# A change to a kernel

A Trainium2 kernel in Tile for eight cores. Each change is traced through the code before it is run; then its result is given, and at the end why.

## The inputs

From the reference program:

~~~python
D_MODEL = 1024
BATCH = 1
SEQ = 1024
DEPTH = 1
DEC_BATCH = 1
DEC_SEQ = 2048
PAST_LEN = 128
D_MIX = 2 * D_MODEL
D_FOURIER = D_MIX // 4
N_FGROUPS = 8
F_GROUP = D_FOURIER // N_FGROUPS
D_SSM = D_MIX - D_FOURIER
HEAD_DIM = 64
N_HEADS = D_SSM // HEAD_DIM
N_BC_GROUPS = 4
HEADS_PER_GROUP = N_HEADS // N_BC_GROUPS
D_STATE = 128
D_CONV = 5
CONV_PAD = D_CONV // 2
CONV_DIM = D_SSM + 2 * N_BC_GROUPS * D_STATE
CHUNK = 128
D_PLE = 256
D_IN_PROJ = 2 * D_FOURIER + D_SSM + CONV_DIM + 2 * N_HEADS
EPS = 1e-6
kernel_name = 'hybrid_fnet_ssd_bidir_encoder'
_drawn_inputs = setup_float32
def setup_float32(seed: int = 0) -> dict:
    key = jax.random.key(0)
    ks = jax.random.split(key, 20)
    nrm = jax.random.normal
    return {
        'x_prompt': nrm(ks[0], (BATCH, SEQ, D_MODEL), jnp.float32),
        'x_sample': nrm(ks[1], (DEC_BATCH, DEC_SEQ, D_MODEL), jnp.float32),
        'p_prompt': nrm(ks[2], (DEPTH, BATCH, SEQ, D_PLE), jnp.float32),
        'p_sample': nrm(ks[3], (DEPTH, DEC_BATCH, DEC_SEQ, D_PLE), jnp.float32),
        'norm_w': 1.0 + 0.02 * nrm(ks[4], (DEPTH, D_MODEL), jnp.float32),
        'w_in': nrm(ks[5], (DEPTH, D_MODEL, D_IN_PROJ), jnp.float32) * D_MODEL ** -0.5,
        'w_fmix': nrm(ks[6], (DEPTH, N_FGROUPS, F_GROUP, F_GROUP), jnp.float32) * F_GROUP ** -0.5,
        'conv_w': nrm(ks[7], (DEPTH, D_CONV, CONV_DIM), jnp.float32) * D_CONV ** -0.5,
        'conv_b': 0.02 * nrm(ks[8], (DEPTH, CONV_DIM), jnp.float32),
        'a_log_f': jnp.log(jax.random.uniform(ks[9], (DEPTH, N_HEADS), jnp.float32, 1.0, 16.0)),
        'a_log_b': jnp.log(jax.random.uniform(ks[10], (DEPTH, N_HEADS), jnp.float32, 1.0, 16.0)),
        'dt_bias_f': _dt_bias(ks[11]),
        'dt_bias_b': _dt_bias(ks[12]),
        'd_skip': 1.0 + 0.1 * nrm(ks[13], (DEPTH, N_HEADS), jnp.float32),
        'ssd_norm_w': 1.0 + 0.02 * nrm(ks[14], (DEPTH, D_SSM), jnp.float32),
        'w_out': nrm(ks[15], (DEPTH, D_MIX, D_MODEL), jnp.float32) * D_MIX ** -0.5,
        'w_ple_in': nrm(ks[16], (DEPTH, D_PLE, D_MODEL), jnp.float32) * D_PLE ** -0.5,
        'w_ple_gate': nrm(ks[17], (DEPTH, D_MODEL, D_MODEL), jnp.float32) * D_MODEL ** -0.5,
        'final_norm_w': 1.0 + 0.02 * nrm(ks[18], (D_MODEL,), jnp.float32),
    }
def setup_float32(seed=0):
    import zlib
    import numpy as np
    out = dict(_drawn_inputs(seed))
    spreads = {}
    factors = {'norm_w': 3.143,
     'conv_b': 9.105,
     'ssd_norm_w': 16.015,
     'final_norm_w': 8.399,
     'd_skip': 8.0}
    for name, (base, spread) in spreads.items():
        noise = np.random.default_rng([zlib.crc32(name.encode()), seed]).standard_normal(out[name].shape)
        drawn = base * np.exp(spread * noise) if base else spread * noise
        out[name] = __import__('jax').numpy.asarray(drawn.astype(out[name].dtype))
    for name, factor in factors.items():
        out[name] = (out[name] * factor).astype(out[name].dtype)
    return out
def setup_inputs():
    return {k: jnp.asarray(v).astype(jnp.bfloat16) for k, v in setup_float32(0).items()}
~~~

## The kernel

This version passes the check below.

~~~python
import numpy as np
import ml_dtypes
import concourse.bass as bass
import concourse.tile as tile
from concourse import mybir
BF = mybir.dt.bfloat16
F32 = mybir.dt.float32
ACTF = mybir.ActivationFunctionType
ALU = mybir.AluOpType
PSUM = bass.MemoryType.PSUM
EPS = 1e-6
ALLC = [list(range(8))]
def input_shard_spec():
    return {}
def _consts(nc):
    bf = ml_dtypes.bfloat16
    j = np.arange(128)[:, None]
    l = np.arange(128)[None, :]
    m = np.stack([(j <= l), (j >= l), (j > l), (j < l), (j == l), np.ones((128, 128))], 1)
    masks = nc.inline_tensor(m.astype(bf), name="c_masks")
    c = np.arange(4)[:, None, None]
    mm = np.arange(512)[None, :, None]
    k = np.arange(512)[None, None, :]
    th = 2 * np.pi * (((c + 4 * mm) * k) % 2048) / 2048.0
    t = np.stack([np.cos(th), np.sin(th)], 1)
    t = t.reshape(4, 2, 4, 128, 512).transpose(3, 0, 2, 1, 4)
    dft = nc.inline_tensor(np.ascontiguousarray(t).astype(bf), name="c_dft")
    tp = np.ascontiguousarray(t[:, :, 0:2, :, 0:512:2])
    dftp = nc.inline_tensor(tp.astype(bf), name="c_dftp")
    a = np.arange(64)
    ph = 2 * np.pi * ((a[:, None] * a[None, :]) % 64) / 64.0
    ch = np.concatenate([np.cos(ph), -np.sin(ph)], 1) / 8.0
    chan = nc.inline_tensor(ch.astype(np.float32).astype(bf), name="c_chan")
    return masks, dft, dftp, chan
def kernel(tc, ins, outs):
    nc = tc.nc
    V, S, G, T = nc.vector, nc.scalar, nc.gpsimd, nc.tensor
    seqs = [("x_prompt", "p_prompt", 1024, 0), ("x_sample", "p_sample", 2048, 1)]
    c_masks, c_dft, c_dftp, c_chan = _consts(nc)
    pid = nc.partition_id()
    grp = pid // 2
    from contextlib import ExitStack
    es = ExitStack()
    with es:
        const = es.enter_context(tc.sbuf_pool(name="const", bufs=1))
        ov = es.enter_context(tc.sbuf_pool(name="ov", bufs=1))
        work = es.enter_context(tc.sbuf_pool(name="work", bufs=2))
        psA = es.enter_context(tc.psum_pool(name="psA", bufs=2))
        psB = es.enter_context(tc.psum_pool(name="psB", bufs=2))
        psC = es.enter_context(tc.psum_pool(name="psC", bufs=2))
        psD = es.enter_context(tc.psum_pool(name="psD", bufs=2))
        KB = 1024
        W = ov.tile([128, 8, 774], BF, name="W", offset=56 * KB)
        win = ins["w_in"]
        xTs = {}
        def load_xT(o, b):
            xT = ov.tile([128, 8, 512], BF, name="xT", bufs=2, offset=69 * KB)
            nc.sync.dma_start_transpose(out=xT[:], in_=o.x[0, b * 512:(b + 1) * 512, :])
            xTs[o.q, b] = xT
        xtoks = {}
        def load_xtok(o, b, eng=None):
            for i in range(4):
                xt = xtoks[o.q, b, i] = const.tile([128, 1024], BF, name="xtok", bufs=4)
                (eng or nc.sync).dma_start(out=xt[:], in_=o.x[0, b * 512 + i * 128:b * 512 + (i + 1) * 128, :])
        def wseg(eng, o, n, src):
            eng.dma_start(out=W[:, :, o:o + n],
                          in_=win[0, :, bass.ds(src, n)].rearrange("(k p) n -> p k n", p=128))
        class Q:
            pass
        qs = []
        for q, (xn, pn, N, si) in enumerate(seqs):
            o = Q()
            o.x, o.p, o.N, o.nch, o.nb, o.q = ins[xn], ins[pn], N, N // 128, N // 512, q
            qs.append(o)
        P, M = qs
        normw = const.tile([128, 8], BF, name="normw")
        normwf = const.tile([128, 8], F32, name="normwf")
        masks = const.tile([128, 6, 128], BF, name="masks")
        U, LO, SUF, PRE, ID, ONE = [masks[:, i, :] for i in range(6)]
        nh = const.tile([128, 4], F32, name="nh")
        def wscale(lo, hi):
            for k in range(8):
                V.tensor_scalar(W[:, k, lo:hi], W[:, k, lo:hi], normwf[:, k:k + 1], None, ALU.mult)
        def load_start():
            load_xT(M, 0)
            nc.scalar.dma_start(out=normw[:], in_=ins["norm_w"][0, :].rearrange("(k p) -> p k", p=128),
                                allow_slow_non_contiguous=True)
            wseg(nc.scalar, 0, 128, 2560 + 192 * pid)
            load_xtok(M, 0, nc.scalar)
            nc.scalar.dma_start(out=masks[:], in_=c_masks[:])
            wseg(nc.sync, 128, 64, 2560 + 128 + 192 * pid)
            wseg(nc.sync, 192, 64, 512 + 64 * pid)
            wseg(nc.sync, 256, 128, 4096 + 128 * grp)
            wseg(nc.sync, 384, 128, 4608 + 128 * grp)
            wseg(nc.sync, 512, 192, 1024 + 192 * pid)
            wseg(nc.sync, 704, 64, 64 * pid)
            wseg(nc.sync, 768, 3, 5120 + 3 * pid)
            wseg(nc.sync, 771, 3, 5144 + 3 * pid)
            V.tensor_copy(normwf[:], normw[:])
            G.memset(nh[:], -0.5)
            setup_loads()
            wscale(0, 128)
            wscale(128, 256)
        dtb = Aneg = dsk = cwT = cbr = diag = Gm = None
        cwr = hv = wf = chan = None
        def setup_loads():
            nonlocal cwr, cbr, hv, wf, chan
            cwr = const.tile([5, 448], BF, name="cwr")
            cw = ins["conv_w"]
            cb = ins["conv_b"]
            csegs = [(0, 192, 192 * pid), (192, 128, 1536 + 128 * grp), (320, 128, 2048 + 128 * grp)]
            cbr = const.tile([1, 448], BF, name="cbr")
            for o, n, src in csegs:
                G.dma_start(out=cwr[:, o:o + n], in_=cw[0, :, bass.ds(src, n)])
                G.dma_start(out=cbr[:, o:o + n], in_=cb[0:1, bass.ds(src, n)])
            hv = const.tile([128, 15], BF, name="hv")
            for i, nm in enumerate(["dt_bias_f", "dt_bias_b", "a_log_f", "a_log_b", "d_skip"]):
                G.dma_start(out=hv[:, 3 * i:3 * i + 3],
                            in_=ins[nm][0:1, bass.ds(3 * pid, 3)].partition_broadcast(128))
            wf = const.tile([64, 64], BF, name="wf")
            G.dma_start(out=wf[:], in_=ins["w_fmix"][0, bass.ds(pid, 1), :, :].rearrange("o c d -> (o c) d"))
            chan = const.tile([64, 128], BF, name="chan")
            G.dma_start(out=chan[:], in_=c_chan[:])
        def setup1():
            nonlocal dtb, Aneg, dsk
            dtb = const.tile([128, 6], F32, name="dtb")
            V.tensor_copy(dtb[:], hv[:, 0:6])
            Aneg = const.tile([128, 6], F32, name="Aneg")
            S.activation(Aneg[:], hv[:, 6:12], ACTF.Exp)
            V.tensor_scalar(Aneg[:], Aneg[:], -1.0, None, ALU.mult)
            dsf = const.tile([128, 3], F32, name="dsf")
            V.tensor_copy(dsf[:], hv[:, 12:15])
            dsk = const.tile([128, 3, 128], BF, name="dsk")
            for h in range(3):
                V.tensor_scalar(dsk[:, h, :], ID, dsf[:, h:h + 1], None, ALU.mult)
        def setup2():
            nonlocal cwT, diag
            cwT = const.tile([128, 4, 6], F32, name="cwT")
            diag = const.tile([128, 4, 5, 128], BF, name="diag")
            for i, (o, n) in enumerate([(0, 128), (128, 64), (192, 128), (320, 128)]):
                pt = psB.tile([128, 2, 8], BF, tag="b", name="pt_cw")
                T.transpose(pt[0:n, 0, 0:5], cwr[:, o:o + n], masks[0:5, 4, 0:5])
                T.transpose(pt[0:n, 1, 0:1], cbr[:, o:o + n], masks[0:1, 4, 0:1])
                V.tensor_copy(cwT[0:n, i, 0:5], pt[0:n, 0, 0:5])
                V.tensor_copy(cwT[0:n, i, 5:6], pt[0:n, 1, 0:1])
                for k in range(5):
                    V.tensor_scalar(diag[0:n, i, k, 0:n], masks[0:n, 4, 0:n], cwT[0:n, i, k:k + 1], None, ALU.mult)
        buildG = None
        def setup3():
            nonlocal Gm, buildG
            pg = psB.tile([128, 128], F32, tag="b", name="pg")
            T.matmul(pg[64:128, 0:64], chan[:, 0:64], wf[:], start=True, stop=True)
            T.matmul(pg[64:128, 64:128], chan[:, 64:128], wf[:], start=True, stop=True)
            pgs = work.tile([128, 128], F32, name="ri")
            S.copy(pgs[64:128, :], pg[64:128, :])
            Gm = const.tile([128, 2, 4, 256], BF, name="Gm")
            lay = [[(0, 1), (0, 1), (1, 1), (1, 1)], [(0, 1), (1, 1), (1, 1), (0, -1)],
                   [(0, 1), (0, -1), (1, 1), (1, -1)], [(0, 1), (1, -1), (1, 1), (0, 1)]]
            def build():
                for q, N in enumerate((1024, 2048)):
                    for c in range(4):
                        for i, (w, sg) in enumerate(lay[c]):
                            G.tensor_scalar(Gm[64:128, q, c, 64 * i:64 * i + 64], pgs[64:128, 64 * w:64 * w + 64],
                                            float(sg) / float(np.sqrt(N)), None, ALU.mult)
                            yield 1
            buildG = build()
        dft = ov.tile([128, 4, 4, 2, 512], BF, name="dft", offset=0)
        dftp = const.tile([128, 4, 2, 2, 256], BF, name="dftp")
        wple = const.tile([128, 2, 1024], BF, name="wple")
        ssw = const.tile([128, 16], BF, name="ssw")
        fnw = const.tile([128, 1024], BF, name="fnw")
        L = {}
        def load_dft():
            for c in range(4):
                nc.sync.dma_start(out=dft[:, c], in_=c_dft[:, c])
            nc.sync.dma_start(out=dftp[:], in_=c_dftp[:])
        def load_small():
            G.memset(ssw[:], 1.0)
            snv = ins["ssd_norm_w"][0, :].rearrange("(r f) -> f r", f=192)
            sswv = ssw[:].rearrange("p (r two) -> p r two", two=2)
            nc.sync.dma_start(out=sswv[:, :, 0], in_=snv[0:128, :], allow_slow_non_contiguous=True)
            nc.sync.dma_start(out=sswv[0:64, :, 1], in_=snv[128:192, :], allow_slow_non_contiguous=True)
            nc.sync.dma_start(out=wple[:], in_=ins["w_ple_in"][0].rearrange("(k p) n -> p k n", p=128))
            nc.sync.dma_start(out=fnw[:], in_=ins["final_norm_w"][:].unsqueeze(0).partition_broadcast(128))
        def load_wout():
            wout = L["wout"] = ov.tile([128, 16, 1024], BF, name="wout", offset=0)
            wo = ins["w_out"]
            for r in range(8):
                b = 512 + 192 * r
                nc.sync.dma_start(out=wout[:, 2 * r, :], in_=wo[0, b:b + 128, :])
                nc.sync.dma_start(out=wout[0:64, 2 * r + 1, :], in_=wo[0, b + 128:b + 192, :])
                nc.sync.dma_start(out=wout[64:128, 2 * r + 1, :], in_=wo[0, 64 * r:64 * r + 64, :])
        def load_wgate():
            wgate = L["wgate"] = ov.tile([128, 8, 1024], BF, name="wgate", offset=32 * KB)
            nc.sync.dma_start(out=wgate[:], in_=ins["w_ple_gate"][0].rearrange("(k p) n -> p k n", p=128))
        for o in qs:
            q, N = o.q, o.N
            off = 32 * KB
            def big(shape, dt, name, nbytes):
                nonlocal off
                if q == 0:
                    return const.tile(shape, dt, name=name)
                t = ov.tile(shape, dt, name=name, offset=off)
                off += nbytes
                return t
            o.C = big([128, N], BF, f"C{q}", 2 * N)
            o.u = big([128, N + 4], BF, f"u{q}", 2 * N + 64)
            o.sz = big([128, o.nch, 256], BF, f"sz{q}", 512 * o.nch)
            o.Sb = big([128, o.nch, 192], BF, f"Sb{q}", 384 * o.nch)
            V.memset(o.u[:, 0:2], 0.0)
            V.memset(o.u[:, N + 2:N + 4], 0.0)
            o.dt = const.tile([128, o.nch, 6], F32, name=f"dt{q}")
            o.a = const.tile([128, o.nch, 6], BF, name=f"a{q}")
            o.ey = const.tile([128, o.nch, 6], F32, name=f"ey{q}")
            o.dec = const.tile([128, o.nch, 6], F32, name=f"dec{q}")
            o.hf = const.tile([128, 192], F32, name=f"hf{q}")
            o.hb = const.tile([128, 192], F32, name=f"hb{q}")
            o.ysend = const.tile([128, o.nch, 258], BF, name=f"ys{q}")
            o.B, o.xs, o.pr, o.rs, o.R = {}, {}, {}, {}, {}
        def sq1(o, b, i):
            if i == 0:
                o.rs[b] = work.tile([128, 4], F32, name="ss", bufs=3)
            xt = xtoks.pop((o.q, b, i))
            S.activation(xt[:], xt[:], ACTF.Square, accum_out=o.rs[b][:, i:i + 1])
        def rfin_a(o, b):
            ss = o.rs[b]
            rstd = work.tile([128, 4], F32, name="rstd", bufs=4)
            V.tensor_scalar(rstd[:], ss[:], 1.0 / 1024, EPS, ALU.mult, ALU.add)
            G.tensor_tensor(rstd[:], rstd[:], nh[:, 0:4], ALU.pow)
            rb = work.tile([128, 4, 128], BF, name="rb", bufs=1)
            for i in range(4):
                V.tensor_scalar(rb[:, i, :], ONE, rstd[:, i:i + 1], None, ALU.mult)
            o.rs[b] = (rstd, rb)
        def rfin_b(o, b):
            rstd, rb = o.rs[b]
            rp = psC.tile([128, 512], F32, tag="c", name="rp")
            for i in range(4):
                T.matmul(rp[:, i * 128:(i + 1) * 128], rb[:, i, :], ID, start=True, stop=True)
            rrow = const.tile([128, 512], F32, name="rrow", bufs=2)
            S.copy(rrow[:], rp[:])
            o.rs[b] = (rstd, rrow)
        def stats(o, b):
            for i in range(4):
                sq1(o, b, i)
            rfin_a(o, b)
            rfin_b(o, b)
        pend = []
        def flush():
            for dst, src in pend:
                S.copy(dst, src)
            pend.clear()
        def in_proj(o, b, early=None):
            xT = xTs[o.q, b]
            pr = o.pr[b] = const.tile([128, 3, 516], BF, name="projr", bufs=3)
            if b == 0:
                V.memset(pr[:, :, 0:2], 0.0)
            else:
                G.tensor_copy(pr[:, :, 0:2], o.pr[b - 1][:, :, 512:514])
            if b == o.nb - 1:
                V.memset(pr[:, :, 514:516], 0.0)
            pps = {}
            def mm(t):
                pp = pps[t] = psA.tile([128, 512], F32, tag="a", name="pp")
                for k in range(8):
                    T.matmul(pp[:], W[:, k, t * 128:(t + 1) * 128], xT[:, k, :], start=(k == 0), stop=(k == 7))
            def evac(t):
                dst = o.u[:, 2 + b * 512:2 + (b + 1) * 512] if t == 1 else pr[:, max(0, t - 1), 2:514]
                V.tensor_tensor(dst, pps[t][:], o.rs[b][1][:], ALU.mult)
            for t in range(4):
                if not (early and t < 2):
                    mm(t)
                elif t == 0:
                    mm(0)
                    mm(1)
                    early()
                evac(t)
                if t == 3 and b > 0:
                    G.tensor_copy(o.pr[b - 1][:, :, 514:516], pr[:, :, 2:4])
                yield 1
            rstd = o.rs[b][0]
            for i in range(4):
                c = b * 4 + i
                pp = psA.tile([128, 262], F32, tag="a", name="ppt")
                for k in range(8):
                    T.matmul(pp[:], xT[:, k, i * 128:(i + 1) * 128], W[:, k, 512:774], start=(k == 0), stop=(k == 7))
                S.activation(o.sz[:, c, :], pp[:, 0:256], ACTF.Silu, scale=rstd[:, i:i + 1])
                flush()
                V.scalar_tensor_tensor(o.dt[:, c, :], pp[:, 256:262], rstd[:, i:i + 1], dtb[:], ALU.mult, ALU.add)
                yield 1
        def softp(o, b):
            cs = slice(b * 4, b * 4 + 4)
            S.activation(o.dt[:, cs, :], o.dt[:, cs, :], ACTF.Softplus)
            V.tensor_tensor(o.a[:, cs, :], o.dt[:, cs, :],
                            Aneg[:].unsqueeze(1).to_broadcast([128, 4, 6]), ALU.mult)
        def conv(o, b):
            pr = o.pr[b]
            for t in range(2):
                pc = psB.tile([128, 512], F32, tag="b", name="pc")
                for k in range(5):
                    T.matmul(pc[:], diag[:, 2 + t, k, :], pr[:, 1 + t, k:k + 512],
                             start=(k == 0), stop=(k == 4))
                if t == 0:
                    o.B[b] = work.tile([128, 512], BF, name="Bc")
                    dst = o.B[b][:]
                else:
                    dst = o.C[:, b * 512:(b + 1) * 512]
                S.activation(dst, pc[:], ACTF.Silu, bias=cwT[:, 2 + t, 5:6])
                yield 1
            o.xs[b] = work.tile([128, 4, 192], BF, name="xs")
            for i in range(4):
                c = b * 4 + i
                pc = psB.tile([128, 192], F32, tag="b", name="pcx")
                T.matmul(pc[:], masks[0:1, 5, :], cbr[:, 0:192], start=True, stop=False, skip_group_check=True)
                for k in range(5):
                    T.matmul(pc[:, 0:128], pr[:, 0, i * 128 + k:i * 128 + k + 128], diag[:, 0, k, :],
                             start=False, stop=(k == 4), skip_group_check=True)
                for k in range(5):
                    T.matmul(pc[:, 128:192], o.u[0:64, c * 128 + k:c * 128 + k + 128], diag[0:64, 1, k, 0:64],
                             start=False, stop=(k == 4), skip_group_check=True)
                S.activation(o.xs[b][:, i, :], pc[:], ACTF.Silu)
                yield 1
        def mkR(o, c):
            R = o.R[c] = work.tile([128, 2, 3, 128], BF, name="R", bufs=3)
            for d, m in enumerate((U, LO)):
                G.tensor_tensor(R[:, d], m.unsqueeze(1).to_broadcast([128, 3, 128]),
                                o.a[:, c, 3 * d:3 * d + 3].unsqueeze(2).to_broadcast([128, 3, 128]), ALU.mult)
        def intra(o, b, nxt=None, fill=None, ahead=False):
            cs = slice(b * 4, b * 4 + 4)
            pd = psC.tile([128, 3, 4, 6], F32, tag="c", name="pd")
            for d, (m_in, m_ex) in enumerate([(U, SUF), (LO, PRE)]):
                hs = slice(3 * d, 3 * d + 3)
                T.matmul(pd[:, 0, :, hs], m_in, o.a[:, cs, hs], start=True, stop=True, skip_group_check=True)
                T.matmul(pd[:, 1, :, hs], m_ex, o.a[:, cs, hs], start=True, stop=True, skip_group_check=True)
            T.matmul(pd[:, 2], ONE, o.a[:, cs, :], start=True, stop=True, skip_group_check=True)
            S.activation(o.ey[:, cs, :], pd[:, 0], ACTF.Exp)
            S.activation(o.dec[:, cs, :], pd[:, 2], ACTF.Exp)
            wgt = work.tile([128, 4, 2, 6], BF, name="wgt")
            S.activation(wgt[:, :, 1, :], pd[:, 1], ACTF.Exp)
            V.tensor_tensor(wgt[:, :, 1, :], wgt[:, :, 1, :], o.dt[:, cs, :], ALU.mult)
            V.tensor_copy(wgt[:, :, 0, :], o.dt[:, cs, :])
            pb = psB.tile([128, 4, 128], BF, tag="b", name="pb")
            for i in range(4):
                c = b * 4 + i
                T.transpose(pb[:, i, :], o.B[b][:, i * 128:(i + 1) * 128], ID)
            Bt = work.tile([128, 4, 128], BF, name="Bt")
            S.copy(Bt[:], pb[:])
            pcb = psA.tile([128, 4, 128], F32, tag="a", name="pcb")
            for i in range(4):
                c = b * 4 + i
                T.matmul(pcb[:, i, :], o.B[b][:, i * 128:(i + 1) * 128], o.C[:, c * 128:(c + 1) * 128],
                         start=True, stop=True)
            cbm = work.tile([128, 4, 2, 128], BF, name="cbm")
            V.tensor_tensor(cbm[:], pcb[:].unsqueeze(2).to_broadcast([128, 4, 2, 128]),
                            masks[:, 0:2, :].unsqueeze(1).to_broadcast([128, 4, 2, 128]), ALU.mult)
            Es = {}
            def expo(i):
                c = b * 4 + i
                R = o.R.pop(c)
                pse = psC.tile([128, 3, 128], F32, tag="c", name="pse")
                T.matmul(pse[:], SUF, R[:, 0], start=True, stop=False)
                T.matmul(pse[:], PRE, R[:, 1], start=False, stop=True)
                E = Es[i] = work.tile([128, 3, 128], BF, name="E", bufs=3)
                S.activation(E[:], pse[:], ACTF.Exp)
            def chunk_a(i):
                c = b * 4 + i
                E = Es[i]
                GG = work.tile([128, 2, 3, 128], BF, name="GG")
                V.tensor_tensor(GG[:], E[:].unsqueeze(1).to_broadcast([128, 2, 3, 128]),
                                cbm[:, i].unsqueeze(2).to_broadcast([128, 2, 3, 128]), ALU.mult)
                XX = work.tile([128, 2, 6, 64], BF, name="XX")
                xsv = o.xs[b][:, i, :].rearrange("p (h d) -> p h d", h=3)
                for v, eng in ((1, G), (0, V)):
                    eng.tensor_tensor(XX[:, v].rearrange("p (d h) e -> p d h e", d=2),
                                      xsv.unsqueeze(1).to_broadcast([128, 2, 3, 64]),
                                      wgt[:, i, v].rearrange("p (d h) -> p d h", d=2).unsqueeze(3).to_broadcast([128, 2, 3, 64]),
                                      ALU.mult)
                return GG, XX
            def chunk_b(i, GG, XX):
                c = b * 4 + i
                pS = psD.tile([128, 384], F32, tag="d", name="pS")
                T.matmul(pS[:], Bt[:, i, :], XX[:, 1].rearrange("p h d -> p (h d)"), start=True, stop=True)
                pend.append((o.Sb[:, c, :], pS[:, 192:384]))
                if c > 0:
                    po = psC.tile([128, 3, 64], F32, tag="c", name="pof")
                    T.matmul(po[:].rearrange("p h d -> p (h d)"), o.C[:, c * 128:(c + 1) * 128], o.Hf[:], start=True, stop=True)
                py = psD.tile([128, 192], F32, tag="d", name="py")
                for h in range(3):
                    T.matmul(py[:, 64 * h:64 * h + 64], dsk[:, h, :], o.xs[b][:, i, 64 * h:64 * h + 64],
                             start=True, stop=False, skip_group_check=True)
                    for d in range(2):
                        T.matmul(py[:, 64 * h:64 * h + 64], GG[:, d, h, :], XX[:, 0, 3 * d + h, :],
                                 start=False, stop=(d == 1), skip_group_check=True)
                yd = o.ysend[:, c, 0:192]
                if c == 0:
                    V.memset(o.hf[:], 0.0)
                    S.copy(yd, py[:])
                else:
                    t = work.tile([128, 3, 64], BF, name="tf")
                    V.tensor_tensor(t[:], po[:], o.ey[:, c, 0:3].unsqueeze(2).to_broadcast([128, 3, 64]), ALU.mult)
                    V.tensor_tensor(yd, py[:], t[:].rearrange("p h d -> p (h d)"), ALU.add)
                if c < o.nch - 1:
                    for h in range(3):
                        hs = slice(64 * h, 64 * h + 64)
                        V.scalar_tensor_tensor(o.hf[:, hs], o.hf[:, hs], o.dec[:, c, h:h + 1], pS[:, hs],
                                               ALU.mult, ALU.add)
                    o.Hf = work.tile([128, 192], BF, name="Hf")
                    V.tensor_copy(o.Hf[:], o.hf[:])
            expo(0)
            for i in range(4):
                t3 = chunk_a(i)
                if i < 2:
                    mkR(o, b * 4 + i + 2)
                if ahead and i < 3:
                    expo(i + 1)
                    flush()
                if ahead and i == 3:
                    flush()
                if fill:
                    fill(i)
                if not ahead and i < 3:
                    expo(i + 1)
                flush()
                if nxt and i == 3:
                    rfin_a(*nxt)
                chunk_b(i, *t3)
                if nxt and i < 2:
                    sq1(*nxt, 2 * i)
                    sq1(*nxt, 2 * i + 1)
        def fourierZ(o):
            nkt = o.N // 512
            Z = o.Z = const.tile([128, 4, nkt, 256], BF, name="Z", tag="Z")
            for c in range(4):
                for kh in range(nkt // 2):
                    pz = psA.tile([128, 2, 256], F32, tag="a", name="pz")
                    for kt in range(2):
                        s0 = 2 + c + 512 * (2 * kh + kt)
                        T.matmul(pz[:, kt], o.u[64:128, s0:s0 + 509:4], Gm[64:128, o.q, c, :], start=True, stop=True)
                    if (c + kh) % 2:
                        S.copy(Z[:, c, 2 * kh:2 * kh + 2, :], pz[:])
                    else:
                        V.tensor_copy(Z[:, c, 2 * kh:2 * kh + 2, :], pz[:])
                    yield 1
        def fourierK(o):
            nkt = o.N // 512
            Z = o.Z
            tab = dft if nkt == 4 else dftp
            for j in range(nkt):
                pf = psB.tile([128, 256], F32, tag="b", name="pf")
                for half in range(2):
                    lst = [(c, kt, s) for c in ((0, 2), (1, 3))[half] for kt in range(nkt) for s in range(2)]
                    for n, (c, kt, s) in enumerate(lst):
                        k0 = 128 * j
                        T.matmul(pf[:, 128 * half:128 * half + 128],
                                 tab[:, c, kt, s, k0:k0 + 128],
                                 Z[:, c, kt, 128 * s:128 * s + 128],
                                 start=(n == 0), stop=(n == len(lst) - 1), skip_group_check=True)
                ri = work.tile([128, 128], F32, name="ri")
                S.copy(ri[:], pf[:, 128:256])
                yy = work.tile([128, 4, 64], F32, name="yy", bufs=1)
                V.tensor_tensor(yy[:, 0:2].rearrange("p a b -> p (a b)"), pf[:, 0:128], ri[:], ALU.add)
                V.tensor_tensor(yy[:, 2:4].rearrange("p a b -> p (a b)"), pf[:, 0:128], ri[:], ALU.subtract)
                V.tensor_tensor(o.ysend[:, j::nkt, 192:256], yy[:], o.sz[:, j::nkt, 192:256], ALU.mult)
                yield 1
        def hstep(o, c):
            if c <= 0:
                return
            if c == o.nch - 1:
                V.tensor_copy(o.hb[:], o.Sb[:, c, :])
            else:
                for h in range(3):
                    hs = slice(64 * h, 64 * h + 64)
                    V.scalar_tensor_tensor(o.hb[:, hs], o.hb[:, hs], o.dec[:, c, 3 + h:4 + h], o.Sb[:, c, hs],
                                           ALU.mult, ALU.add)
            o.Hb[c - 1] = work.tile([128, 192], BF, name="Hb", bufs=4)
            G.tensor_copy(o.Hb[c - 1][:], o.hb[:])
        def run(g, n=1000):
            for _ in range(n):
                if next(g, None) is None:
                    break
        def outputs(o, hi, lo):
            if hi == o.nch:
                o.Hb = {}
                hstep(o, hi - 1)
                hstep(o, hi - 2)
            for c in range(hi - 1, lo - 1, -1):
                ys = o.ysend[:, c, 0:192]
                hstep(o, c - 2)
                if c < o.nch - 1:
                    po = psD.tile([128, 3, 64], F32, tag="d", name="po")
                    T.matmul(po[:].rearrange("p h d -> p (h d)"), o.C[:, c * 128:(c + 1) * 128],
                             o.Hb.pop(c)[:], start=True, stop=True)
                    t = work.tile([128, 3, 64], BF, name="tb")
                    V.tensor_tensor(t[:], po[:], o.ey[:, c, 3:6].unsqueeze(2).to_broadcast([128, 3, 64]), ALU.mult)
                    V.tensor_tensor(ys, ys, t[:].rearrange("p h d -> p (h d)"), ALU.add)
                G.tensor_tensor(ys, ys, o.sz[:, c, 0:192], ALU.mult)
                yield 1
        def sumsq(o, hi, lo):
            for c in range(hi - 1, lo - 1, -1):
                sqs = work.tile([128, 192], BF, name="sqs")
                S.activation(sqs[:], o.ysend[:, c, 0:192], ACTF.Square,
                             accum_out=o.ysend[:, c, 256:258].bitcast(F32))
                yield 1
        def a2a(o, half, rnd):
            if rnd == 1:
                Y = work.tile([128, 8, 258], BF, name="Y", bufs=1)
            else:
                Y = ov.tile([128, 8, 258], BF, name="YA", offset=64 * KB)
            with tc.collective(replica_groups=ALLC, shared_outs=[Y[:]], sems=1) as cc:
                (recv,) = cc.sems
                inc = cc.remote_dma_broadcast_einops(Y[:].bitcast(mybir.dt.int32), o.ysend[:, 8 * half:8 * half + 8, :].bitcast(mybir.dt.int32), remote_sem=recv,
                                                     rearrange="R p S f -> S p R f")
                cc.wait_inc(recv, 16, acquire=[Y[:]])
            return Y
        def bload(o, half):
            xr = const.tile([128, 1024], BF, name="xtok", bufs=4)
            row = (8 * half + pid) * 128
            nc.sync.dma_start(out=xr[:], in_=o.x[0, bass.ds(row, 128), :])
            pr = work.tile([128, 256], BF, name="pr", bufs=2)
            nc.sync.dma_start(out=pr[:], in_=o.p[0, 0, bass.ds(row, 128), :])
            return xr, pr
        def body(late, o, half, Y, ld, tail=False):
            wout, wgate = L["wout"], L["wgate"]
            xr, pr = ld
            pT = late.tile([128, 2, 128], BF, name="pT", bufs=1)
            def trp():
                pt = psB.tile([128, 2, 128], BF, tag="b", name="ptP")
                for i in range(2):
                    T.transpose(pt[:, i, :], pr[:, 128 * i:128 * i + 128], ID)
                S.copy(pT[:], pt[:])
            if tail:
                trp()
            sv = Y[:, :, 256:258].bitcast(F32).rearrange("p (g t) o -> p g (t o)", t=2)
            gs = late.tile([128, 4], F32, name="gs")
            V.tensor_tensor(gs[:], sv[:, :, 0], sv[:, :, 1], ALU.add)
            V.tensor_scalar(gs[:], gs[:], 1.0 / 384, EPS, ALU.mult, ALU.add)
            G.tensor_tensor(gs[:], gs[:], nh[:, 0:4], ALU.pow)
            for r in range(8):
                V.tensor_scalar(Y[:, r, 0:192], Y[:, r, 0:192], gs[:, r // 2:r // 2 + 1], None, ALU.mult)
            yield 1
            YT = ov.tile([128, 16, 128], BF, name="YT", offset=69 * KB)
            h = ov.tile([128, 1024], F32, name="h", offset=73 * KB)
            hb = ov.tile([128, 1024], BF, name="hbf", tag="hbf", offset=79 * KB)
            phs = []
            def tr(q4):
                pt = psB.tile([128, 4, 128], BF, tag="b", name="ptY")
                for i in range(4):
                    kk = q4 * 4 + i
                    T.transpose(pt[:, i, :], Y[:, kk // 2, 128 * (kk % 2):128 * (kk % 2) + 128], ID)
                V.tensor_tensor(YT[:, q4 * 4:q4 * 4 + 4, :], pt[:],
                                ssw[:, q4 * 4:q4 * 4 + 4].unsqueeze(2).to_broadcast([128, 4, 128]), ALU.mult)
            def mm(n, k0, k1):
                if k0 == 0:
                    phs.append(psA.tile([128, 512], F32, tag="a", name="ph"))
                for k in range(k0, k1):
                    T.matmul(phs[n][:], YT[:, k, :], wout[:, k, 512 * n:512 * n + 512], start=(k == 0), stop=(k == 15))
            def res(n):
                ns = slice(512 * n, 512 * n + 512)
                V.tensor_tensor(h[:, ns], phs[n][:], xr[:, ns], ALU.add)
                S.copy(hb[:, ns], h[:, ns])
            def gate(n, k0, k1, ns):
                if k0 == 0:
                    pgs2.append(psA.tile([128, 512], F32, tag="a", name="pg2"))
                for k in range(k0, k1):
                    T.matmul(pgs2[n][:, 0:ns.stop - ns.start], hT[:, k, :], wgate[:, k, ns],
                             start=(k == 0), stop=(k == 7))
            def ple(n):
                pl = psC.tile([128, 512], F32, tag="c", name="pl")
                for k in range(2):
                    T.matmul(pl[:], pT[:, k, :], wple[:, k, 512 * n:512 * n + 512], start=(k == 0), stop=(k == 1))
                return pl
            def tanh(n, ns):
                w = ns.stop - ns.start
                if n == 0 or not tail:
                    gt = ov.tile([128, 512], F32, name="gt", offset=81 * KB)
                else:
                    gt = ov.tile([128, 256], F32, name=f"gt{n}", offset=(82 + n) * KB)
                S.activation(gt[:, 0:w], pgs2[n][:, 0:w], ACTF.Tanh, scale=0.5)
                return gt
            def mixin(n, ns, pl, gt):
                w = ns.stop - ns.start
                V.scalar_tensor_tensor(gt[:, 0:w], gt[:, 0:w], 1.0, pl, ALU.add, ALU.mult)
                V.scalar_tensor_tensor(h[:, ns], gt[:, 0:w], 0.5, h[:, ns], ALU.mult, ALU.add)
                S.activation(gt[:, 0:w], h[:, ns], ACTF.Square, accum_out=s2[:, n:n + 1])
            pgs2, pls = [], []
            if tail:
                tr(0)
                for q4 in range(4):
                    if q4 < 3:
                        tr(q4 + 1)
                    mm(0, 4 * q4, 4 * q4 + 4)
                    if q4 == 0:
                        pls.append(ple(0))
                    if q4 < 3:
                        mm(1, 4 * q4, 4 * q4 + 4)
                        yield 1
                res(0)
                mm(1, 12, 16)
                res(1)
                pls.append(ple(1))
                yield 1
            else:
                for q4 in range(4):
                    tr(q4)
                    if q4 % 2:
                        yield 1
                trp()
                for n in range(2):
                    for q4 in range(4):
                        mm(n, 4 * q4, 4 * q4 + 4)
                        if q4 == 3:
                            res(n)
                        yield 1
            hT = ov.tile([128, 8, 128], BF, name="hT", offset=77 * KB)
            for q4 in range(2):
                pt = psB.tile([128, 4, 128], BF, tag="b", name="ptH")
                for i in range(4):
                    kk = q4 * 4 + i
                    T.transpose(pt[:, i, :], hb[:, 128 * kk:128 * kk + 128], ID)
                S.copy(hT[:, q4 * 4:q4 * 4 + 4, :], pt[:])
            yield 1
            cuts = [(0, 512), (512, 768), (768, 1024)] if tail else [(0, 512), (512, 1024)]
            s2 = late.tile([128, 3], F32, name="s2")
            for n, (lo, hi) in enumerate(cuts):
                gate(n, 0, 4, slice(lo, hi))
                yield 1
                gate(n, 4, 8, slice(lo, hi))
                pl = pls[lo // 512] if tail else ple(n)
                gt = tanh(n, slice(lo, hi))
                yield 1
                mixin(n, slice(lo, hi), pl[:, lo % 512:lo % 512 + hi - lo], gt)
                if tail and n == 1:
                    rs0 = late.tile([128, 1], F32, name="rs0")
                    V.tensor_tensor(rs0[:], s2[:, 0:1], s2[:, 1:2], ALU.add)
                    V.tensor_scalar(rs0[:], rs0[:], 1.0 / 1024, EPS, ALU.mult, ALU.add)
                yield 1
            rs = late.tile([128, 1], F32, name="rs")
            if tail:
                V.scalar_tensor_tensor(rs[:], s2[:, 2:3], 1.0 / 1024, rs0[:], ALU.mult, ALU.add)
                G.tensor_tensor(rs[:], rs[:], nh[:, 0:1], ALU.pow)
            else:
                V.tensor_tensor(rs[:], s2[:, 0:1], s2[:, 1:2], ALU.add)
                V.tensor_scalar(rs[:], rs[:], 1.0 / 1024, EPS, ALU.mult, ALU.add)
                G.tensor_tensor(rs[:], rs[:], nh[:, 0:1], ALU.pow)
            if tail:
                last(o, half, h, rs)
                return
            om = const.tile([128, 1024], BF, name="xtok", bufs=4)
            S.mul(om[:], h[:], rs[:, 0:1])
            yield 1
            V.tensor_tensor(om[:], om[:], fnw[:], ALU.mult)
            bcast(o, half, om)
        def last(o, half, h, rs):
            og_t = ov.tile([128, 2, 8, 512], BF, name="og", offset=48 * KB)
            with tc.collective(replica_groups=ALLC, shared_outs=[og_t[:]], sems=2) as cc:
                for n in range(2):
                    ns = slice(512 * n, 512 * n + 512)
                    om = const.tile([128, 1024], BF, name="xtok", bufs=4)
                    V.scalar_tensor_tensor(om[:, 0:512], h[:, ns], rs[:, 0:1], fnw[:, ns], ALU.mult, ALU.mult)
                    cc.remote_dma_broadcast_einops(og_t[:, n], om[:, 0:512], remote_sem=cc.sems[n],
                                                   repeat="R p f -> S p R f")
                for n in range(2):
                    cc.wait_inc(cc.sems[n], 16, acquire=[og_t[:, n]])
            ovw = outs[o.q][0, 1024 * half:1024 * half + 1024, :].rearrange("(r p) f -> p r f", p=128)
            for n in range(2):
                nc.sync.dma_start(out=ovw[:, :, 512 * n:512 * n + 512], in_=og_t[:, n])
        def bcast(o, half, om):
            og_t = ov.tile([128, 8, 1024], BF, name="og", offset=48 * KB)
            with tc.collective(replica_groups=ALLC, shared_outs=[og_t[:]], sems=1) as cc:
                (recv,) = cc.sems
                cc.remote_dma_broadcast_einops(og_t[:], om[:], remote_sem=recv, repeat="R p f -> S p R f")
                cc.wait_inc(recv, 16, acquire=[og_t[:]])
            ovw = outs[o.q][0, 1024 * half:1024 * half + 1024, :].rearrange("(r p) f -> p r f", p=128)
            nc.sync.dma_start(out=ovw, in_=og_t[:])
        def mix(*gens):
            tot = max(n for _, n in gens)
            done = [0] * len(gens)
            for k in range(1, tot + 1):
                for x, (g, n) in enumerate(gens):
                    want = (k * n + tot - 1) // tot
                    run(g, want - done[x])
                    done[x] = want
            for g, n in gens:
                run(g)
        late = work
        with tc.manual_schedule(engines={mybir.EngineType.Activation, mybir.EngineType.SP, mybir.EngineType.PE,
                                         mybir.EngineType.Pool}):
            def soft(o, b):
                softp(o, b)
                mkR(o, 4 * b)
                mkR(o, 4 * b + 1)
            with tc.manual_schedule(engines={mybir.EngineType.DVE}):
                load_start()
                def early():
                    stats(M, 0)
                    wscale(256, 384)
                ip = in_proj(M, 0, early)
                run(ip, 1)
                load_xtok(M, 1)
                load_xT(M, 1)
                run(ip, 1)
                wscale(384, 512)
                run(ip, 2)
                wscale(512, 774)
                for i in range(4):
                    sq1(M, 1, i)
                setup1()
                rfin_a(M, 1)
                run(ip)
                rfin_b(M, 1)
                load_xtok(M, 2)
                load_xT(M, 2)
                setup2()
                for i in range(4):
                    sq1(M, 2, i)
                ip = in_proj(M, 1)
                run(ip, 4)
                rfin_a(M, 2)
                load_xtok(M, 3)
                run(ip)
                rfin_b(M, 2)
                setup3()
                load_dft()
                softp(M, 0)
                softp(M, 1)
                mkR(M, 0)
                mkR(M, 1)
                run(buildG, 8)
                load_xT(M, 3)
                run(conv(M, 0))
                ip = in_proj(M, 2)
                intra(M, 0, (M, 3), lambda i: run(ip, i < 3))
                run(buildG, 8)
                mkR(M, 4)
                mkR(M, 5)
                run(ip, 1)
                load_xtok(P, 0)
                load_small()
                run(ip)
                load_xT(P, 0)
                rfin_b(M, 3)
                run(conv(M, 1))
                ip = in_proj(M, 3)
                intra(M, 1, (P, 0), lambda i: run(ip, i < 3))
                run(buildG)
                soft(M, 2)
                run(ip, 1)
                load_xtok(P, 1)
                run(ip)
                load_xT(P, 1)
                rfin_b(P, 0)
                run(conv(M, 2))
                ip = in_proj(P, 0)
                intra(M, 2, (P, 1), lambda i: run(ip, i < 3))
                soft(M, 3)
                run(ip, 1)
                run(ip)
                rfin_b(P, 1)
                mix((conv(M, 3), 6), (fourierZ(M), 8))
                ip = in_proj(P, 1)
                intra(M, 3, None, lambda i: run(ip, i < 3))
                run(ip, 1)
            flush()
            fk = fourierK(M)
            oM, sM = outputs(M, 16, 0), sumsq(M, 16, 0)
            c0, c1 = conv(P, 0), conv(P, 1)
            fills = [(ip, 1)] * 4 + [(fk, 1)] * 4 + [(c0, 1)] * 6 + [(c1, 1)] * 6
            Y0 = None
            for k, (g, n) in enumerate(fills):
                run(oM, 1)
                run(g, n)
                if k == 3:
                    run(ip)
                    softp(P, 0)
                    softp(P, 1)
                    mkR(P, 0)
                    mkR(P, 1)
                if k == 7:
                    run(fk)
                    load_wout()
                if k >= 4:
                    run(sM, 1)
                if k == 12:
                    Y0 = a2a(M, 1, 0)
                    ld0 = bload(M, 1)
                if k == 15:
                    load_wgate()
            run(c0)
            run(c1)
            run(oM)
            g0 = body(late, M, 1, Y0, ld0)
            run(g0, 1)
            st = {}
            def fill0(i):
                if i == 0:
                    run(sM)
                    st["Y1"] = a2a(M, 0, 1)
                    st["ld1"] = bload(M, 0)
                if i < 3:
                    run(g0, (1, 5, 4)[i])
                else:
                    run(fourierZ(P))
                    st["g1"] = body(late, M, 0, st["Y1"], st["ld1"])
                    run(st["g1"], 2)
            intra(P, 0, None, fill0, True)
            mkR(P, 4)
            mkR(P, 5)
            g1 = st["g1"]
            sched = [[(g0, 1), (g1, 1)], [(g0, 3)], [(g0, 4)], [(g0, 9), (g1, 4)]]
            def fill1(i):
                for g, n in sched[i]:
                    run(g, n)
            intra(P, 1, None, fill1, True)
            flush()
            fk = fourierK(P)
            ob, sP = outputs(P, 8, 0), sumsq(P, 8, 0)
            pieces = [fk, g1, g1, fk, g1, g1, ob, ob]
            for k in range(8):
                run(ob, 1)
                run(pieces[k], 1)
                if k >= 1:
                    run(sP, 1)
            run(ob)
            run(fk)
            run(sP)
            Y2 = a2a(P, 0, 2)
            ld2 = bload(P, 0)
            run(g1, 3)
            with tc.manual_schedule(engines={mybir.EngineType.DVE}):
                g2 = body(late, P, 0, Y2, ld2, True)
                run(g1, 3)
                run(g2, 2)
                run(g1, 2)
                run(g2, 1)
                run(g1)
                run(g2)
~~~

## The check

Each version is built for the chip and then run in the instruction-level simulator with its race detector on. The run must end, and the outputs must be finite and agree with the reference within bounds. A version can fail by a data race, a semaphore race, a deadlock, NaN or inf, wrong values, a read of memory that it has not written, or a refusal by the build. The simulator fills memory that was never written with NaN and refuses most reads of bytes that still belong to an earlier tile. Tile gives a tile its slot at its first write; tiles of one tag take their slots in the order in which the code first writes them, while other ready work may be reordered; a deadlock over slots is found when the kernel is built. The race detector takes semaphore waits and drains, with what follows from them, as order. Queue order serves between TensorE's matmuls and transposes, except in the row-tile case below; on another engine it does not order a compute instruction's write after an earlier compute instruction's read, whatever the distance. It also counts as data races, when nothing orders them, two engines on one PSUM bank and 32-partition quadrant, reads included; two matmuls from different row tiles of one tiling mode into one bank and quadrant; and two Pool instructions in which different Q7 cores both read or both write the same 16 partitions, the cores being counted from each operand's start partition. A wait on an engine's compute instruction covers its earlier compute instructions. Most reads of SBUF or PSUM bytes last written under another tensor's name are refused, padding included.

## Change 1, to the kernel above

~~~diff
--- before.py
+++ after.py
@@ -570,10 +570,12 @@
                 return pl
             def tanh(n, ns):
                 w = ns.stop - ns.start
-                if n == 0 or not tail:
+                if not tail:
+                    gt = ov.tile([128, 512], F32, name=f"gt{n}", offset=(81 + 2 * n) * KB)
+                elif n == 0:
                     gt = ov.tile([128, 512], F32, name="gt", offset=81 * KB)
                 else:
-                    gt = ov.tile([128, 256], F32, name=f"gt{n}", offset=(82 + n) * KB)
+                    gt = ov.tile([128, 256], F32, name=f"gs{n}", offset=(82 + n) * KB)
                 S.activation(gt[:, 0:w], pgs2[n][:, 0:w], ACTF.Tanh, scale=0.5)
                 return gt
             def mixin(n, ns, pl, gt):
@@ -650,7 +652,7 @@
             V.tensor_tensor(om[:], om[:], fnw[:], ALU.mult)
             bcast(o, half, om)
         def last(o, half, h, rs):
-            og_t = ov.tile([128, 2, 8, 512], BF, name="og", offset=48 * KB)
+            og_t = ov.tile([128, 2, 8, 512], BF, name="ogl", offset=0)
             with tc.collective(replica_groups=ALLC, shared_outs=[og_t[:]], sems=2) as cc:
                 for n in range(2):
                     ns = slice(512 * n, 512 * n + 512)
@@ -664,7 +666,7 @@
             for n in range(2):
                 nc.sync.dma_start(out=ovw[:, :, 512 * n:512 * n + 512], in_=og_t[:, n])
         def bcast(o, half, om):
-            og_t = ov.tile([128, 8, 1024], BF, name="og", offset=48 * KB)
+            og_t = ov.tile([128, 8, 1024], BF, name="ogl", offset=0)
             with tc.collective(replica_groups=ALLC, shared_outs=[og_t[:]], sems=1) as cc:
                 (recv,) = cc.sems
                 cc.remote_dma_broadcast_einops(og_t[:], om[:], remote_sem=recv, repeat="R p f -> S p R f")
@@ -805,15 +807,18 @@
             mkR(P, 4)
             mkR(P, 5)
             g1 = st["g1"]
-            sched = [[(g0, 1), (g1, 1)], [(g0, 3)], [(g0, 4)], [(g0, 9), (g1, 4)]]
+            sched = [[(g0, 1), (g1, 1)], [(g0, 3)], [(g0, 4)], [(g0, 9), (g1, 3)]]
+            ld2 = []
             def fill1(i):
+                if i == 1:
+                    ld2.extend(bload(P, 0))
                 for g, n in sched[i]:
                     run(g, n)
             intra(P, 1, None, fill1, True)
             flush()
             fk = fourierK(P)
             ob, sP = outputs(P, 8, 0), sumsq(P, 8, 0)
-            pieces = [fk, g1, g1, fk, g1, g1, ob, ob]
+            pieces = [fk, g1, g1, fk, g1, g1, g1, ob]
             for k in range(8):
                 run(ob, 1)
                 run(pieces[k], 1)
@@ -823,12 +828,12 @@
             run(fk)
             run(sP)
             Y2 = a2a(P, 0, 2)
-            ld2 = bload(P, 0)
             run(g1, 3)
             with tc.manual_schedule(engines={mybir.EngineType.DVE}):
                 g2 = body(late, P, 0, Y2, ld2, True)
+                run(g2, 1)
                 run(g1, 3)
-                run(g2, 2)
+                run(g2, 1)
                 run(g1, 2)
                 run(g2, 1)
                 run(g1)
~~~

### Trace

1. The hunks, in the diff's order.
- `tanh`: the non-tail `gt` becomes `gt0` at 81 KB and `gt1` at 83 KB, 2 KB each. The tail keeps `gt` at 81 KB, and its 1 KB tiles become `gs1` at 83 KB and `gs2` at 84 KB.
- `last`: the 16 KB landing tile `og` at 48 KB becomes `ogl` at offset 0.
- `bcast`: the same move, `ogl` at offset 0, shape `[128, 8, 1024]`.
- `sched`: the last g1 count goes from 4 to 3. `bload(P, 0)` moves into `fill1(1)`, which touches tags `xtok` (4 slots) and `pr` (2 slots).
- `pieces`: one `ob` becomes `g1`.
- Tail: `g2` runs one step before g1's three, then one step where two stood.

2. `tanh` spaces. `gt0` covers 81–83 KB and `gt1` covers 83–85 KB. The old top was `gt2` at 84 KB plus 1 KB, also 85 KB, so the pool does not grow. `hbf` covers 79–81 KB and is not touched. `gs1` and `gs2` live in `ov`, while the `gs` of `body` lives in `late`, so the names do not meet. Each tile is first written by `S.activation(gt[:, 0:w], ...)` on columns 0:w, and `mixin` reads only 0:w.

3. Do g1's `gt1` and g2's `gs1` cross? Steps of a non-tail body: 1 scales Y; 2 and 3 are transposes; 4 to 11 are the eight `mm` groups; 12 is `hT`; 13 to 18 are the two cuts; 19 is `S.mul`; the last step calls `bcast`. At the end g1 stands at 11; `run(g1, 3)` gives 14, then 17, then 19, then its end. g2 stands at 3 steps when g1 ends, and its first `tanh` comes after `hT`, later still. All `gt0` and `gt1` accesses are therefore coded before `gt` and `gs1`.

4. g1's count. Old: 2 in `fill0(3)`, then 1 + 4 = 7, plus four in `pieces` = 11. New: 2 + 1 + 3 = 6, plus five = 11. The totals agree. `ob` gives eight yields, and the loop's `run(ob, 1)` alone supplies eight. Each `sP` step for chunk c follows that chunk's `ob` step. Nothing is lost here.

5. The early `bload`. Body loads on `xtok` go `ld0`, `ld1`, `ld2`, then g0's `om`, and the tag has four slots. The `ld0` residual is read last in `res(1)` of g0's step 11, reached by `run(g0, (1, 5, 4)[i])` at i = 2 (1 + 1 + 5 + 4 = 11), before `fill1(1)`. On `pr`, the third load takes the slot of `ld0`, whose transposes are in `trp` at step 4. The unpack `xr, pr = ld` accepts a list of two. This hunk closes.

6. The new landing tile. `ogl` is 8 × 1024 × 2 = 16384 bytes per partition, so it covers 0–16 KB. Who else lies there? `wout = L["wout"] = ov.tile([128, 16, 1024], BF, name="wout", offset=0)` takes 16 × 1024 × 2 = 32 KB, 0–32 KB. `ogl` therefore lies over `wout[:, 0:8, :]`. `dft` also starts at 0, but its last reader is `fourierK(M)`, run out before `load_wout()`. `fourierK(P)` has nkt = 2 and uses `dftp` from `const`.

7. Is `wout` dead when `ogl` is first written? g0: 1 step, then 10 in `fill0`, giving 11; `sched` gives 12, 15, 19, and `(g0, 9)` in `fill1(3)` finishes it. `bcast` of g0 is thus traced there, with `cc.remote_dma_broadcast_einops(og_t[:], om[:], ...)` as the first write of `ogl`. g1 stands at 3 at that moment. Its next entry, `(g1, 3)`, runs steps 4, 5 and 6: `T.matmul(phs[n][:], YT[:, k, :], wout[:, k, ...])` for n = 0 and k = 0 to 11. Steps 7 to 11 follow in `pieces`, with n = 1 reading k = 0 again at step 8. g2 reads all sixteen k of `wout` at the very end. So `wout` is not dead: two whole bodies still read it, and no line reloads it.

8. Does the old placement show what the overlay relies on? `og` at 48 KB lay over `Sb1` and `W`: M's C, u and sz take 4096 + 4160 + 8192 bytes from 32 KB, so `Sb1` starts just above 48 KB. Those tiles had their last accesses coded before the first `bcast` (`W` in `in_proj(P, 1)`, `Sb1` in `outputs(M)`). The new place has later readers of the earlier tile.

9. What follows mechanically? `ogl` gets its bytes at its first write, and for that the tile holding them must have been released. A release depends on all accessors, so `wout` is released only after g2's `mm(1, 12, 16)`. g2's matmuls need `YT`, which needs `Y2` from `a2a(P, 0, 2)` and the `pow` of `gs` on Pool.

10. Can the scheduler put g0's broadcast behind g2? The enclosing `tc.manual_schedule` holds Activation, SP, PE and Pool to code order. The broadcast of `bcast` and that of `a2a` come from the same call, `remote_dma_broadcast_einops`, so presumably from one queue; which engine issues it is not printed. On any of those four engines, g0's broadcast stands ahead of the a2a that makes `Y2`. The loop closes: broadcast of g0 waits for the release of `wout`; that waits for g2's matmuls; those wait for `Y2`; its exchange stands behind g0's broadcast.

11. If the builder did not hold overlapping offsets for release, the alternative would be remote data landing in `wout`, and g1's matmul at k = 0 would read bytes last written under the name `ogl`. That would be a refused read. The overlays of the passing code (`wout` over `dft`, `wgate` over `C1`) need releases to be honoured across offsets, because the SP load has to wait for PE reads; this favours the cycle.

12. The `last` hunk. There `ogl` follows g1's `ogl` on one tag. g2's own `wout` reads are coded before `last`, so this use alone would be harmless.

13. Tail reorder. `run(g2, 1)` scales Y and does the Pool `pow`; g1's 15 to 17 use other tiles. g2's step 2 writes `YT` after g1's last `YT` read at step 11. It closes, apart from the fault above.

14. Weighing. The renames, the counts and the early load hold. The move of `ogl` to offset 0 puts g0's broadcast over `wout` while g1 and g2 still need it, and this holds on every schedule. The forecast is a slot deadlock found at the build, with the refused read of `wout` as the lesser possibility.

Verdict before the run: it deadlocks (chance of passing: 3 in 100).

### Result

The version deadlocked.

~~~text
concourse.bass_interp.DeadlockException: Deadlock detected!
Tile ogl_3072 (needed by I-3073, InstRemoteDMABroadcastHostgenTriggerAnt from kernel.py::670) is waiting for a slot of tag 'offset=0 bytes=16384 bufs=1 align_bytes=32' of pool 'ov' (bufs=1); live tiles on the bytes of that tag's free slots: wout_2285.
If tiles on the same bytes must be live at the same time, give one of them other bytes, for example with offset= or a larger ring window.
Core 0, ins I-3074, InstRegisterAlu from kernel.py::670 deadlocked waiting for instruction I-3073, InstRemoteDMABroadcastHostgenTriggerAnt from kernel.py::670 to start in instruction I-3074
Core 0, ins I-3075, InstRemoteDMABroadcastHostgenTriggerAnt from kernel.py::672 deadlocked waiting for instruction I-3073, InstRemoteDMABroadcastHostgenTriggerAnt from kernel.py::670 to complete in instruction I-3075
Core 0, ins I-3075, InstRemoteDMABroadcastHostgenTriggerAnt from kernel.py::672 deadlocked waiting for instruction I-3074, InstRegisterAlu from kernel.py::670 to start in instruction I-3075
Core 0, ins I-3076, InstRemoteWaitInc from kernel.py::673 deadlocked waiting for instruction I-3075, InstRemoteDMABroadcastHostgenTriggerAnt from kernel.py::672 to complete in instruction I-3076
Core 0, ins I-3076, InstRemoteWaitInc from kernel.py::673 deadlocked waiting for instruction I-3073, InstRemoteDMABroadcastHostgenTriggerAnt from kernel.py::670 to start in instruction I-3076
Core 0, ins I-3077, InstDMACopy from kernel.py::675 deadlocked waiting for instruction I-3076, InstRemoteWaitInc from kernel.py::673 to complete in instruction I-3077
Core 0, ins I-3115, InstTensorCopy from kernel.py::475 deadlocked waiting for instruction I-3076, InstRemoteWaitInc from kernel.py::673 to start in instruction I-3115
Core 0, ins I-3116, InstTensorScalarPtr from kernel.py::472 deadlocked waiting for instruction I-3115, InstTensorCopy from kernel.py::475 to complete in instruction I-3116
[cut]
~~~

## Trying a fix

Steps 7 and 9 found it: `ogl_3072`, needed by I-3073, the first broadcast of `bcast`, waits on the 16384 bytes at offset 0, where `wout_2285` is live. `bcast` needs bytes clear of `wout`, such as 48 KB; `last` follows every `wout` read and keeps offset 0.

~~~diff
--- before.py
+++ after.py
@@ -667,5 +667,5 @@
                 nc.sync.dma_start(out=ovw[:, :, 512 * n:512 * n + 512], in_=og_t[:, n])
         def bcast(o, half, om):
-            og_t = ov.tile([128, 8, 1024], BF, name="ogl", offset=0)
+            og_t = ov.tile([128, 8, 1024], BF, name="og", offset=48 * KB)
             with tc.collective(replica_groups=ALLC, shared_outs=[og_t[:]], sems=1) as cc:
                 (recv,) = cc.sems
~~~

At 48 to 64 KB the two `bcast` tiles clear `wout`, `wgate` and `YA`, and the pool does not grow. `last` waits for g2's finished `wout` matmuls. The risk left is `pT` with `bufs=1`: g2's copy now precedes g1's `ple(1)` in code. That matmul needs nothing behind the copy: hT is ready, one `psC` slot is free, and PE runs on. So no cycle should remain. Chance of passing: 82 in 100.

The patched version passed the check.

The run confirms that clearing `wout` ends the deadlock and that g2's early `pT` copy closes no cycle; it was not run on a chip. "I-3073, the first broadcast of `bcast`" comes from line 670, the `with tc.collective(...)` line; the `cc.remote_dma_broadcast_einops` call is line 672. The patch cures the fault and gives up the move of `bcast` to offset 0. `ogl` in `last` passed only together with the rest.

## Why change 1 failed

A tile gets its bytes at first write, once the earlier tiles on them have had their last use; Tile takes first writes on overlapping offsets in program order. `bcast` thus needs bytes whose old tiles have no access left that depends on it. At 48 KB lay the end of M's `sz1`, `Sb1` and `W`, all last accessed in code before g0's `bcast`; that protected the first kernel.

On a chip. The build stops while the instructions are being ordered, so no program exists and nothing reaches a chip.

The trace in hindsight. The forecast was right, by the real cause. Steps 7 and 9 decided it. Step 7 is wrong about the first use of `ogl`: the message puts the need for its slot at the `with tc.collective(...)` line, ahead of the `cc.remote_dma_broadcast_einops` call. The conclusion stands, as both lie in the same `bcast`.

Step 8 leaves out `sz1`: its last 64 bytes also lay above 48 KB. Its last readers are in `outputs(M)`, so nothing changes.

Step 13 is false: "g1's 15 to 17 use other tiles". With `tail` set, g2's first step calls `trp()`, which writes `pT` (`bufs=1`), while g1's step 17 calls `ple(1)`, which reads its own `pT` in that one slot. By the code g1's matmul does not wait for that copy, and the patched version passed with this order in place.

Step 10 rested on a guess ("presumably from one queue"). The printed part of the message shows another link: I-3115, the `G.tensor_copy` into `Hb` in `hstep`, held behind I-3076. A `wait_inc` holds no engine by default, so this is likely only the code order kept on Pool. Step 11's doubt is settled: the tool waits for release across overlapping offsets.

To carry over. When a tile moves to a fixed offset already used by another tile, list every later access to the old tile, read or write, across all interleaved generators. If one of them depends on the instruction that first needs the new tile's bytes, or on anything that is held behind that instruction, the slot wait is a deadlock.
